# A change to a kernel

A Trainium2 kernel in raw Bass. Each change is traced through the code before it is run; then its result is given, and at the end why.

## The inputs

From the reference program:

~~~python
D_MODEL = 1024
BATCH = 1
SEQ = 256
DEPTH = 2
HEAD_DIM = 64
N_HEADS_MOBA = 4
N_HEADS_FOX = 4
N_HEADS_MLA = 4
N_HEADS_DIL = 4
W_MOBA = N_HEADS_MOBA * HEAD_DIM
W_FOX = N_HEADS_FOX * HEAD_DIM
W_DIL = N_HEADS_DIL * HEAD_DIM
MOBA_BLOCK = 256
MOBA_TOPK = 3
MOBA_Q_CHUNK = 64
Q_BLOCK = 128
MLA_Q_RANK = 192
MLA_KV_RANK = 128
MLA_NOPE_DIM = 64
MLA_ROPE_DIM = 32
MLA_V_DIM = 64
MLA_Q_UP = N_HEADS_MLA * (MLA_NOPE_DIM + MLA_ROPE_DIM)
MLA_KV_UP = N_HEADS_MLA * (MLA_NOPE_DIM + MLA_V_DIM)
W_MLA = N_HEADS_MLA * MLA_V_DIM
DILATED_CONFIGS = ((128, 1), (512, 4), (2048, 16))
ROPE_THETA = 10000.0
RMS_EPS = 1e-6
D_FF = -(-8 * D_MODEL // (3 * 256)) * 256
IN_SIZES = (3 * W_MOBA, 3 * W_FOX, N_HEADS_FOX, MLA_Q_RANK, MLA_KV_RANK, MLA_ROPE_DIM, 3 * W_DIL)
D_IN = 3 * W_MOBA + 3 * W_FOX + N_HEADS_FOX + MLA_Q_RANK + MLA_KV_RANK + MLA_ROPE_DIM + 3 * W_DIL
MIX_WIDTH = W_MOBA + W_FOX + W_MLA + W_DIL
CHUNK = 64
D_FF_2 = 2816
CONV_W = D_MODEL
CONV_K = 3
def setup_inputs(seed=0):
    out = dict(first_inputs(seed))
    for name, value in second_inputs(seed + 1).items():
        if name != "x":
            out[name + "_2"] = value
    return out
def setup_inputs(seed=0):
    import zlib
    import numpy as np
    out = dict(_drawn_inputs(seed))
    spreads = {}
    factors = {'g_mla_q': 8.0,
     'g_mla_kv': 5.022,
     'ffn1_post_2': 3.288,
     'b_gate_2': 26.604,
     'b_pool_group_2': 8.0,
     'pool_scale_2': 2.949,
     'ffn2_pre_2': 2.682,
     'ffn2_post_2': 3.986}
    for name, (base, spread) in spreads.items():
        noise = np.random.default_rng([zlib.crc32(name.encode()), seed]).standard_normal(out[name].shape)
        drawn = base * np.exp(spread * noise) if base else spread * noise
        out[name] = __import__('jax').numpy.asarray(drawn.astype(out[name].dtype))
    for name, factor in factors.items():
        out[name] = (out[name] * factor).astype(out[name].dtype)
    return out
~~~

## The kernel

This version passes the check below. Parts that the changes do not touch are left out, as marked.

~~~python
from contextlib import ExitStack
import numpy as np
import concourse.bass as bass
from concourse import mybir
F32 = mybir.dt.float32
F32R = mybir.dt.float32r
BF16 = mybir.dt.bfloat16
I32 = mybir.dt.int32
ALU = mybir.AluOpType
ACT = mybir.ActivationFunctionType
AX_X = mybir.AxisListType.X
P = 128
S = 256
# ... lines 14 to 17 left out
NJ = DFF // FC
LAYERS = 2
H = 4
HD = 64
# ... lines 22 to 26 left out
NEG = 1.0e30
ROPE_THETA = 10000.0
# ... lines 29 to 33 left out
W, R = 4, 3
UNIT = 2048
LAT0, MQ0, MV, DQ0, UPS, DV, FQ0, FV = 0, 2, 4, 5, 7, 8, 9, 11
# ... lines 37 to 75 left out
M0, M1, D0, D1, L0, F0, L1, F1 = range(8)
# ... lines 77 to 79 left out
def build(nc, A, out):
    with ExitStack() as ctx:
        def sb(name, shape, dt=F32):
            return ctx.enter_context(nc.sbuf_tensor(name, shape, dt))
        def sem(name):
            return ctx.enter_context(nc.semaphore(name))
        def two(name):
            return [sem(f"{name}{t}") for t in range(2)]
        Dp = ctx.enter_context(nc.psum_tensor("Dp", [P, 2048], F32))
        Gp = ctx.enter_context(nc.psum_tensor("Gp", [P, 1024], F32))
        Tp = ctx.enter_context(nc.psum_tensor("Tp", [P, 1024], F32))
# ... lines 91 to 94 left out
        def T(b, n=512, p=P):
            return Tp[0:p, b * 512:b * 512 + n]
# ... lines 97 to 116 left out
        ident = sb("ident", [P, P])
        prm = sb("prm", [P, 160])
        st = sb("st", [P, 81])
        sm = sb("sm", [P, 4, 32])
        causal = sb("causal", [P, S])
        dilm = sb("dilm", [P, S])
        dilc = sb("dilc", [P, S])
        upper = sb("upper", [P, 2, P])
        band = sb("band", [P, 4, 384])
        posi = sb("posi", [P, 2], I32)
        cosh = sb("cosh", [P, 2, 32])
        sinh = sb("sinh", [P, 2, 32])
        cosr = sb("cosr", [P, 2, 16])
        sinr = sb("sinr", [P, 2, 16])
        Z = sb("Z", [P, 10968])
        half = st[:, 0:2]
# ... lines 133 to 171 left out
        freq = Z[:, 2248:2280]
        red = Z[:, 2304:2368].rearrange("p (t d) -> p t d", t=2)
        cred = Z[:, 2368:2432].rearrange("p (t d) -> p t d", t=2)
        ang = Z[:, 2432:2496].rearrange("p (t d) -> p t d", t=2)
        trn = Z[:, 2496:2560].rearrange("p (t d) -> p t d", t=2)
        posf = Z[:, 2560:2562]
        rows_a, rows_b = Z[:, 2600:2728], Z[0:32, 2728:2856]
        dist = Z[:, 3000:3256].bitcast(I32)
        back = Z[:, 4296:4552].bitcast(I32)
        low = Z[:, 3256:3512].bitcast(I32)
        ok = Z[:, 3512:3768]
# ... lines 183 to 192 left out
        bgate = Z[:, 8192:10240]
        loaded = [sem(f"loaded{i}") for i in range(R)]
# ... lines 195 to 204 stand in the diff
        x_out = sem("x_out")
        y_c0, ysq, ygd = two("y_c0"), two("ysq"), two("ygd")
        ysum, yrs, xr = two("ysum"), two("yrs"), two("xr")
        xt, gn, ahi, alo = two("xt"), two("gn"), two("ahi"), two("alo")
        xsq, xsum, xrs = two("xsq"), two("xsum"), two("xrs")
        silu, fm, tf, fhi, flo = two("silu"), two("fm"), two("tf"), two("fhi"), two("flo")
        lat_out, pfree, kvo = two("lat_out"), two("pfree"), two("kvo")
# ... lines 212 to 216 left out
        fg_dve, fg_act, fg_sum, cum_put = sem("fg_dve"), sem("fg_act"), sem("fg_sum"), sem("cum_put")
        qk_t, q_out, k_out = sem("qk_t"), sem("q_out"), sem("k_out")
        s_done, masked, maxed, neg_max = sem("s_done"), sem("masked"), sem("maxed"), sem("neg_max")
        p_ready, dil_p, dil_s, recd = sem("p_ready"), sem("dil_p"), sem("dil_s"), sem("recd")
        p_turned, pT_act, pT_dve = sem("p_turned"), sem("pT_act"), sem("pT_dve")
        o_done, o_norm, o_turned, o_hi, o_lo = (sem("o_done"), sem("o_norm"), sem("o_turned"), sem("o_hi"),
                                                sem("o_lo"))
        z_act, z_dve, sig = two("z_act"), two("z_dve"), two("sig")
        pooled, d_hi, d_lo = sem("pooled"), sem("d_hi"), sem("d_lo")
        yp_f, yp_hi, yp_lo = sem("yp_f"), sem("yp_hi"), sem("yp_lo")
        u_turned, u_out, tap0, taps = sem("u_turned"), sem("u_out"), sem("tap0"), sem("taps")
        b_turned, conv, cv_hi, cv_lo = sem("b_turned"), sem("conv"), sem("cv_hi"), sem("cv_lo")
# ... lines 229 to 288 left out
        def o_turn_bank(n):
            if n == L0:
                return T(1, 256)
            return G(1, 256) if n == F1 else T(0, 256)
# ... lines 293 to 295 left out
            return sum(1 + ITEM[m][1] for m in range(n))
        block = ctx.enter_context(nc.Block())
# ... lines 298 to 311 stand in the diff
                r = raw[g % R][:, 0:4 * n].rearrange("p (k n) -> p k n", k=4)
                put(g, [(r[:, 2 * e:2 * e + 2, :], w[l, :, 4 * h + 2 * e:4 * h + 2 * e + 2, c0:c0 + n])
                        for e in range(2)])
            def all_rows(g, w, l, c0):
                r = raw[g % R][:, :].rearrange("p (k n) -> p k n", k=NK)
# ... lines 317 to 381 left out
            for t in range(2):
                for c in range(2):
                    sp.wait_ge(xr[t], 2 * STAGES - 1 + c)
                    sp.dma_start(ov[:, t, 512 * c:512 * c + 512], x[:, t, 512 * c:512 * c + 512]).then_inc(x_out, 16)
# ... lines 386 to 396 stand in the diff
                pool.wait_ge(xsum[t], s + 1)
                pool.tensor_tensor(rsx[:, t:t + 1], tx[:, t:t + 1], half[:, 0:1], ALU.pow).then_inc(xrs[t], 1)
            def y_rstd(t, s):
                eps = EPS * (4.0 if s in HALVED else 1.0)
                pool.wait_ge(ysq[t], 2 * s + 1)
                pool.tensor_scalar(ssy[:, 2 * t:2 * t + 1], ssy[:, 2 * t:2 * t + 1], eps, None, ALU.add
# ... lines 403 to 408 left out
                pool.tensor_tensor(rsy[:, t:t + 1], sy[:, t:t + 1], half[:, 0:1], ALU.pow).then_inc(yrs[t], 1)
            def lat_rstd(t, l):
                pool.wait_ge(lsq[t], 2 * l + 2)
                pool.tensor_scalar(ssm[:, 2 * t:2 * t + 2], ssm[:, 2 * t:2 * t + 2], EPS, None, ALU.add
                                   ).then_inc(lsum[t], 1)
                pool.wait_ge(lsum[t], l + 1)
                pool.tensor_tensor(rsm[:, 2 * t:2 * t + 2], ssm[:, 2 * t:2 * t + 2], half, ALU.pow
                                   ).then_inc(lrs[t], 1)
            def augment(t, l):
                pool.memset(zf[t][:, 0, :, HD + 1:HD + 2], 1.0)
# ... lines 419 to 438 stand in the diff
                for dst, n in ((gmla[:, 0:QR], "g_mla_q"), (gmla[:, QR:QR + KVR], "g_mla_kv"),
                               (bfor[:, :], "b_forget")):
                    pool.dma_start(dst, A[n][l].partition_broadcast(P)).then_inc(gmla_in, 16)
                lat_rstd(0, l)
                x_rstd(1, s)
                pool.dma_start(gp[0][:, :], A["g_post_mix"][l].partition_broadcast(P)).then_inc(gains_in[0], 16)
                pool.dma_start(gp[1][:, :], A["g_post_ffn"][l].partition_broadcast(P)).then_inc(gains_in[0], 16)
# ... lines 446 to 455 left out
                if l == 0:
                    pool.iota(bback, pattern=[[1, S]], base=0, channel_multiplier=-1).then_inc(iotas, 1)
                    pool.iota(bcount, pattern=[[1, S]], base=1, channel_multiplier=0).then_inc(iotas, 1)
                for t in range(2):
                    y_rstd(t, s)
            for l in range(LAYERS):
# ... lines 462 to 464 left out
                for j, n in enumerate(("ffn1_post_2", "mix_post_2", "ffn2_post_2")):
                    pool.dma_start(gp[j][:, :], A[n][l].partition_broadcast(P)).then_inc(gains_in[1], 16)
# ... lines 467 to 471 left out
                pool.dma_start(bgate, A["b_gate_2"][l].partition_broadcast(P)).then_inc(bgate_in, 16)
# ... lines 473 to 480 left out
        def _(act):
            act.dma_start(rows_a[0:16, :], A["g_pre_mix"].rearrange("l (k p) -> (l k) p", p=P)).then_inc(first_par, 16)
            act.dma_start(posi[:, :], A["positions"].rearrange("a (t p) -> p (a t)", p=P),
                          allow_slow_non_contiguous=True).then_inc(pos_loaded, 16)
            def cast(g, c0, n, rows=P):
# ... lines 486 to 492 stand in the diff
                    if l:
                        act.wait_ge(pg_done, 4 * l[0] + 4)
# ... lines 495 to 499 left out
                elif g == base1(l[0]) + UPS:
                    cast(g, 0, 512)
# ... lines 502 to 507 stand in the diff
                elif g == base1(l[0]) + UPS:
                    cast(g, 512, 768, QRH)
                else:
                    cast(g, 2 * LAT, 2 * LAT)
            def refill(freed):
                g = freed + W
                if g <= LAST:
                    hi_a(g)
                    hi_b(g)
# ... lines 517 to 526 left out
                                     ).then_inc(ysq[t], 1)
            def turned_hi(t, c, s):
                act.wait_ge(gn[t], 2 * s + c + 1)
# ... lines 530 to 536 stand in the diff
                                     accum_out=ssx[:, t:t + 1]).then_inc(xsq[t], 1)
            def boundary(s, last, after_squares, after_refill, first_eviction):
                square_y(0, 0, s, last)
# ... lines 540 to 585 left out
                    ffn_step(1, F, k - 2, g0)
                    refill(g0 + k - 2)
# ... lines 588 to 604 stand in the diff
            def latents(t, l):
                act.wait_ge(xrs[t], s_mix1(l) + 1)
                act.wait_ge(done[t], used(base1(l) + LAT0 + 1))
                nc.scalar.activation(ZL(t), D(t, 1, LAT), ACT.Copy, scale=rsx[:, t:t + 1]).then_inc(lat_out[t], 1)
                act.wait_ge(lat_out[t], l + 1)
                for j, (c0, n) in enumerate(((H, QR), (H + QR, KVR))):
                    nc.scalar.activation(lat_junk[:, 2 * t + j, 0:n], ZL(t, c0, n), ACT.Square, scale=float(n) ** -0.5,
                                         accum_out=ssm[:, 2 * t + j:2 * t + j + 1]).then_inc(lsq[t], 1)
            def latents_hi(t, l):
                act.wait_ge(lt[t], l + 1)
                nc.scalar.activation(b_hi[0:QRH, 5:7, tile(t)], T(1, 256, QRH).rearrange("p (k s) -> p k s", k=2),
                                     ACT.Copy).then_inc(lhi[t], 1)
                nc.scalar.activation(b_hi[:, 7, tile(t)], T(1)[:, 256:384], ACT.Copy).then_inc(lhi[t], 1)
            def ups(t, l):
# ... lines 619 to 621 left out
                nc.scalar.activation(vm[:, t, :, :], kv[:, :, 1, :], ACT.Copy).then_inc(kvo[t], 1)
                nc.scalar.activation(zq[:, t, :, :], D(t, 0, 384).rearrange("p (h d) -> p h d", h=H), ACT.Copy
                                     ).then_inc(pfree[t], 1)
            def values_moba(t, l):
                mix1_eviction(t, 2, l, ZM(t, 512, 256), D(t, 0, 256))
# ... lines 627 to 632 left out
            def q_turned(n, l):
                dq = pick(n)[0]
                act.wait_ge(qk_t, 16 * l + 2 * n + 1)
                nc.scalar.activation(qT[0:dq], T(0, 512, dq).rearrange("p (h s) -> p h s", h=H), ACT.Copy
                                     ).then_inc(q_out, 1)
# ... lines 638 to 644 left out
            def p_out(n, l):
# ... lines 646 to 651 left out
                nc.scalar.activation(pT[0], src.rearrange("p (h s) -> p h s", h=H), ACT.Copy).then_inc(pT_act, 1)
            def heads_hi(n, l):
# ... lines 654 to 656 left out
                nc.scalar.activation(b_hi[:, c:c + 2, tile(t)], o_turn_bank(n).rearrange("p (k s) -> p k s", k=2),
                                     ACT.Copy).then_inc(o_hi, 1)
# ... lines 659 to 669 stand in the diff
                nc.scalar.activation(fg[3], fg[4], ACT.Ln).then_inc(fg_act, 1)
                refill(b + 2)
                softmax(M0, l)
                latents_hi(1, l)
                refill(b + 3)
                p_out(M0, l)
# ... lines 676 to 726 left out
            def mix2_eviction(t, q, i, l, dst):
# ... lines 728 to 731 left out
                nc.scalar.activation(dst, D(t, q % 2), ACT.Copy, scale=rsx[:, t:t + 1]).then_inc(z_act[t], 1)
            def mixing2(l):
# ... lines 734 to 744 left out
                def u_copy(i):
                    act.wait_ge(u_turned, 4 * l + i + 1)
                    t, c = divmod(i, 2)
                    nc.scalar.activation(quad(cols_of(ZE), c, t), by4(quarter_bank(i)), ACT.Copy).then_inc(u_out, 1)
# ... lines 749 to 757 left out
                def gated_hi(t, c):
                    act.wait_ge(gt[t], 2 * l + c + 1)
                    nc.scalar.activation(quad(b_hi, c, t), by4(turn_bank(t, c)), ACT.Copy).then_inc(ghi[t], 1)
# ... lines 761 to 801 left out
                for k in range(NK):
                    nc.scalar.activation(cols_of(ZA)[:, k, :], cols_of(ZE)[:, k, :], ACT.Copy,
                                         scale=prm[:, 80 + 24 * l + 16 + k:80 + 24 * l + 17 + k]).then_inc(tap0, 1)
# ... lines 805 to 830 left out
                gated_hi(1, 1)
                refill(b + 33)
# ... lines 833 to 850 stand in the diff
                g0 = b + FFN1
                boundary(s, g0 - 1, *hooks, lambda: ffn_step(0, f_1(l), 1, g0))
                swiglu(f_1(l), g0)
                if l + 1 < LAYERS:
                    end_of_ffn(s_ffn1(l), f_1(l), g0, lambda: latents(0, l + 1))
# ... lines 856 to 866 left out
        def _(dve):
# ... lines 868 to 872 left out
            def lo(g, e):
                dve.wait_ge(hi_done, 2 * g + e + 1)
                if any(g == base1(l) + UPS for l in range(LAYERS)):
                    if e == 0:
                        low_part(g, 0, 512)
                    else:
                        low_part(g, 512, 768, QRH)
                elif any(g in (base1(l), base1(l) + 1) for l in range(LAYERS)):
                    low_part(g, 2 * LAT * e, 2 * LAT)
                else:
                    low_part(g, 1024 * e, 1024)
            def refill(freed):
                for e in range(2):
                    if freed + W <= LAST:
                        lo(freed + W, e)
# ... lines 888 to 914 left out
            def gained(t, c, s):
                dve.wait_ge(xt[t], 2 * s + c + 1)
                if t == 1:
                    dve.wait_ge(alo[0], 2 * s + c + 1)
                elif s:
                    dve.wait_ge(alo[1], 2 * s - 1 + c)
                g0 = gain_col(s) + 4 * c
                V.tensor_tensor(by4(stage[:, c, :]), by4(turn_bank(t, c)),
                                prm[:, g0:g0 + 4].unsqueeze(2).broadcast_to([P, 4, P]), ALU.mult).then_inc(gn[t], 1)
            def turned_lo(t, c, s):
                dve.wait_ge(ahi[t], 2 * s + c + 1)
                V.tensor_tensor(quad(a_lo, c, t), by4(stage[:, c, :]), quad(a_hi, c, t).bitcast(F32), ALU.subtract
                                ).then_inc(alo[t], 1)
# ... lines 928 to 982 left out
            def nothing():
                pass
# ... lines 985 to 1034 stand in the diff
                for j, dil in enumerate((4, 16)):
                    V.tensor_scalar(low, dist, dil - 1, None, ALU.bitwise_and).then_inc(mask_step, 1)
                    dve.wait_ge(mask_step, 3 + 3 * j)
                    V.tensor_scalar(dilm[:, :], low, 0.0, None, ALU.is_equal).then_inc(mask_step, 1)
                    dve.wait_ge(mask_step, 4 + 3 * j)
                    V.tensor_tensor(dilc[:, :], dilc[:, :], dilm[:, :], ALU.add).then_inc(mask_step, 1)
                    dve.wait_ge(mask_step, 5 + 3 * j)
# ... lines 1042 to 1053 stand in the diff
                V.tensor_scalar(bw2[:, 0:P], bcount[:, 0:P], float(w), None, ALU.min).then_inc(band_step, 1)
                dve.wait_ge(band_step, n + 3)
# ... lines 1056 to 1060 left out
                V.tensor_scalar(band[:, g, S:384], bw1[:, 0:P], 1.0 / w, None, ALU.mult).then_inc(band_step, 1)
                dve.wait_ge(band_step, n + 7)
                V.tensor_tensor(band[:, g, 0:P], band[:, g, 0:P], ident[:, :], ALU.subtract).then_inc(band_step, 1)
# ... lines 1064 to 1066 left out
            def bands(k):
                if k == 5:
                    dve.wait_ge(iotas, 3)
                    V.tensor_scalar(bw0, bback, 0.0, None, ALU.is_ge).then_inc(band_step, 1)
# ... lines 1071 to 1079 left out
            def latent_key_rope(t, l):
                kr = ZL(t, H + QR + KVR, ROPE_D).rearrange("p (e d) -> p e d", e=2)
                if l == 0 and t == 0:
                    dve.wait_ge(tab_act, 4)
# ... lines 1084 to 1090 left out
                V.tensor_tensor(zk[:, t, :, HD:HD + 16], heads(kr_tmp[:, t, 0, 16:32]), heads(kr_tmp[:, t, 1, 0:16]),
                                ALU.subtract).then_inc(kr_rope[t], 1)
                V.tensor_tensor(zk[:, t, :, HD + 16:HD + 32], heads(kr_tmp[:, t, 1, 16:32]),
                                heads(kr_tmp[:, t, 0, 0:16]), ALU.add).then_inc(kr_rope[t], 1)
            def latent_query_rope(t, l):
# ... lines 1096 to 1105 left out
                V.tensor_tensor(q[:, :, 0, :], q[:, :, 0, :], w[:, :, 1, :], ALU.subtract).then_inc(q_rope[t], 1)
                V.tensor_tensor(q[:, :, 1, :], q[:, :, 1, :], w[:, :, 0, :], ALU.add).then_inc(q_rope[t], 1)
            def latents_lo(t, l):
                dve.wait_ge(lhi[t], 2 * l + 2)
                V.tensor_tensor(b_lo[0:QRH, 5:7, tile(t)], T(1, 256, QRH).rearrange("p (k s) -> p k s", k=2),
                                b_hi[0:QRH, 5:7, tile(t)].bitcast(F32), ALU.subtract).then_inc(llo[t], 1)
                V.tensor_tensor(b_lo[:, 7, tile(t)], T(1)[:, 256:384], b_hi[:, 7, tile(t)].bitcast(F32), ALU.subtract
                                ).then_inc(llo[t], 1)
            def rotate(t, l, unit, i, dst, turned):
# ... lines 1115 to 1128 left out
                V.tensor_tensor(v[:, :, 0, :], v[:, :, 0, :], w[:, :, 1, :], ALU.subtract).then_inc(turned, 1)
                V.tensor_tensor(v[:, :, 1, :], v[:, :, 1, :], w[:, :, 0, :], ALU.add).then_inc(turned, 1)
            def rotate_moba(t, l):
                rotate(t, l, MQ0 + 1, 1, ZM(t, 0, 512), rope_m[t])
# ... lines 1133 to 1144 left out
            def forget_b(l):
                dve.wait_ge(fg_act, 2 * l + 1)
                V.tensor_scalar(fg[4], fg[2], 1.0, None, ALU.add).then_inc(fg_dve, 1)
            def forget_c(l):
# ... lines 1149 to 1151 left out
                V.tensor_tensor(fg[0], fg[1], fg[3], ALU.subtract).then_inc(fg_dve, 1)
            def forget_sums(l):
                dve.wait_ge(fg_sum, l + 1)
                cum = T(0, 8).rearrange("p (t h) -> p t h", t=2)
                V.tensor_scalar(cumq, cum, HD ** 0.5, None, ALU.mult).then_inc(cum_put, 1)
                V.tensor_scalar(cumk, cum, -HD ** 0.5, None, ALU.mult).then_inc(cum_put, 1)
            def k_turned(n, l):
# ... lines 1159 to 1161 left out
                V.tensor_copy(kT[0:dq, :, tile(t)], T(1, 512, dq).rearrange("p (h s) -> p h s", h=H)
                              ).then_inc(k_out, 1)
            def mask(n, l):
                _, scale, m, _ = pick(n)
# ... lines 1166 to 1171 stand in the diff
                V.scalar_tensor_tensor(out=probs[t], in0=score_view(n), scalar=scale,
                                       in1=m[:, S - nk:S].unsqueeze(1).broadcast_to([P, H, nk]),
                                       op0=ALU.mult, op1=ALU.add).then_inc(masked, 1)
# ... lines 1175 to 1186 left out
            def dil_sums(n, l):
                dve.wait_ge(dil_p, 2 * l + ITEM[n][1] + 1)
                V.tensor_reduce(sums(n), probs[ITEM[n][1]], AX_X, ALU.add).then_inc(dil_s, 1)
# ... lines 1190 to 1197 left out
            def normalise(n, l):
# ... lines 1199 to 1202 left out
                V.tensor_tensor(o_buf(n).rearrange("p (h d) -> p h d", h=H),
                                value_bank(n).rearrange("p (h d) -> p h d", h=H),
                                rec(n).unsqueeze(2).broadcast_to([P, H, HD]), ALU.mult).then_inc(o_norm, 1)
            def heads_lo(n, l):
# ... lines 1207 to 1209 left out
                V.tensor_tensor(b_lo[:, c:c + 2, tile(t)], o_turn_bank(n).rearrange("p (k s) -> p k s", k=2),
                                b_hi[:, c:c + 2, tile(t)].bitcast(F32), ALU.subtract).then_inc(o_lo, 1)
            def mixing1(l):
# ... lines 1213 to 1221 stand in the diff
                forget_b(l)
                latents_norm(1, l)
                latent_key_rope(1, l)
                mask(M0, l)
                maxima(M0, l)
# ... lines 1227 to 1312 left out
            def gate_eviction(t, i, l):
# ... lines 1314 to 1318 left out
                V.scalar_tensor_tensor(out=rows_of(ZB if i < 2 else ZE, t, i % 2), in0=D(t, i % 2),
                                       scalar=rsx[:, t:t + 1], in1=bgate[:, 512 * i:512 * i + 512],
                                       op0=ALU.mult, op1=ALU.add).then_inc(z_dve[t], 1)
            def d_low(g, l):
                dve.wait_ge(d_hi, 4 * l + g + 1)
                V.tensor_tensor(b_lo[:, 2 * g:2 * g + 2, :], quarter_bank(g).rearrange("p (k s) -> p k s", k=2),
                                b_hi[:, 2 * g:2 * g + 2, :].bitcast(F32), ALU.subtract).then_inc(d_lo, 1)
# ... lines 1326 to 1335 left out
            def pool_low(g, l):
                dve.wait_ge(yp_hi, 4 * l + g + 1)
                V.tensor_tensor(b_lo[:, 2 * g:2 * g + 2, :], stage[:, g % 2, :].rearrange("p (k s) -> p k s", k=2),
                                b_hi[:, 2 * g:2 * g + 2, :].bitcast(F32), ALU.subtract).then_inc(yp_lo, 1)
            def conv_tap(s, ks, l):
# ... lines 1341 to 1344 left out
                for k in ks:
                    tap = 80 + 24 * l + 8 * (2 - s) + k
                    V.scalar_tensor_tensor(out=dst[:, k, s:S], in0=src[:, k, 0:S - s], scalar=prm[:, tap:tap + 1],
                                           in1=dst[:, k, s:S], op0=ALU.mult, op1=ALU.add).then_inc(taps, 1)
# ... lines 1349 to 1354 left out
            def conv_low(c, l):
                dve.wait_ge(cv_hi, 2 * l + c + 1)
                V.tensor_tensor(a_lo[:, 4 * c:4 * c + 4, :], cols_of(ZA)[:, 4 * c:4 * c + 4, :],
                                a_hi[:, 4 * c:4 * c + 4, :].bitcast(F32), ALU.subtract).then_inc(cv_lo, 1)
# ... lines 1359 to 1363 left out
            def conv_gated(t, c, l):
# ... lines 1365 to 1369 left out
                V.tensor_tensor(v, v, rows_of(ZE, t, c), ALU.add).then_inc(gated[t], 1)
# ... lines 1371 to 1374 left out
            def mixing2(l):
# ... lines 1376 to 1443 left out
                conv_gated(1, 1, l)
                refill(b + 32)
# ... lines 1446 to 1456 stand in the diff
                boundary(s, g0 - 1, *hooks, lambda: mult(0, f_1(l), 0))
                swiglu(f_1(l), g0, bands if l == 0 else None)
# ... lines 1459 to 1471 left out
        def _(pe):
            mm = nc.tensor.matmul
            def three(o, hi, lo, wh, wl, start, stop):
                mm(o, hi, wh, start=start, stop=False, skip_group_check=True)
                mm(o, hi, wl, start=False, stop=False, skip_group_check=True)
                return mm(o, lo, wh, start=False, stop=stop, skip_group_check=True)
            def split_ready(t, g, e):
                if t == 0:
# ... lines 1480 to 1486 stand in the diff
                    ins = nc.tensor.transpose(turn_bank(t, c)[:, P * k:P * k + P],
                                              x[:, t, 512 * c + P * k:512 * c + P * k + P], ident[:, :])
                ins.then_inc(xt[t], 1)
            def turn_x_both(t, s):
                turn_x(t, s, 0)
                turn_x(t, s, 1)
# ... lines 1493 to 1512 left out
            def swiglu(s, F, g0, end_of_0):
# ... lines 1514 to 1524 left out
                def down(t, j, middle=None):
                    g = g0 + dn_unit(j)
                    hi, lo = f_buf(j, t)
# ... lines 1528 to 1537 left out
                def last_down(t):
                    g = g0 + dn_unit(NJ - 1)
                    hi, lo = f_buf(NJ - 1, t)
# ... lines 1541 to 1577 left out
            def mixing1(l):
                s, b = s_mix1(l), base1(l)
                def latent_half(t, h, middle=None):
                    turned_x_ready(t, s, h)
                    half_rows(t, b + LAT0 + h, h, D(t, 1, LAT), LAT, a_hi, a_lo, middle)
                def chunk(t, u, h, i):
                    if h == 0 and i > 1:
                        pe.wait_ge(pfree[t], 7 * l + i - 1)
                    half_rows(t, b + u + h, h, D(t, 0), 512, a_hi, a_lo)
                def values_chunk(t, u, i):
                    pe.wait_ge(pfree[t], 7 * l + i - 1)
                    all_rows(t, b + u, D(t, 0, 256))
                def ups(t):
# ... lines 1591 to 1598 left out
                    if t == 0:
                        pe.wait_ge(masked, 8 * l + M0 + 1)
                    else:
                        pe.wait_ge(o_norm, 8 * l + D0 + 1)
                    ins = three(D(t, 1), b_hi[:, 7, tile(t)], b_lo[:, 7, tile(t)], whi[g % W][:, 0:512],
                                wlo[g % W][:, 0:512], True, True)
                    ins.then_inc(done[t], 1)
                def turn_latents(t):
                    pe.wait_ge(lnorm[t], 2 * l + 2)
                    for k in range(2):
                        nc.tensor.transpose(T(1, 512, QRH)[:, P * k:P * k + P], ZL(t, H + QRH * k, QRH), ident[:, :])
# ... lines 1610 to 1615 stand in the diff
                def turn_qk(n):
                    kind, t = ITEM[n]
                    dq = pick(n)[0]
                    for e, of in ((0, q_of), (1, k_of)):
                        for h in range(H):
                            ins = nc.tensor.transpose(T(e, 512, dq)[:, P * h:P * h + P], of(kind, t, h), ident[:, :])
# ... lines 1622 to 1658 left out
                def out_part(t, u, n, first, last, middle=None):
# ... lines 1660 to 1672 left out
                            if middle is not None:
                                middle()
# ... lines 1675 to 1700 stand in the diff
                turn_latents(1)
                chunk(1, MQ0, 1, 1)
                pe.wait_ge(cum_put, 2 * l + 2)
                turn_p(M0)
                chunk(0, DQ0, 1, 3)
                values(M0)
# ... lines 1707 to 1714 left out
                pe.wait_ge(o_lo, 8 * l + M0 + 1)
# ... lines 1716 to 1795 left out
            def mixing2(l):
# ... lines 1797 to 1926 left out
                step(1, 35, lambda: turn_x_both(0, s + 1))
                step(1, 36)
            pe.wait_ge(con, 2)
# ... lines 1930 to 1937 stand in the diff
            for l in range(LAYERS):
                swiglu(s_f21(l), f_21(l), base2(l), next_turn(s_f21(l)))
                mixing2(l)
                swiglu(s_f22(l), f_22(l), mixer2(l) + 37, next_turn(s_f22(l)))
_INS = ["x", "positions", "w_in", "b_forget", "g_mla_q", "w_mla_q_up", "g_mla_kv", "w_mla_kv_up", "w_out",
        "g_pre_mix", "g_post_mix", "w_gate", "w_up", "w_down", "g_pre_ffn", "g_post_ffn", "ffn1_pre_2",
# ... lines 1944 to 1959 left out
~~~

## The check

Each version is built for the chip and then run in the instruction-level simulator with its race detector on. The run must end, and the outputs must be finite and agree with the reference within bounds. A version can fail by a data race, a semaphore race, a deadlock, NaN or inf, wrong values, a read of memory that it has not written, or a refusal by the build. The simulator fills memory that was never written with NaN and refuses most reads of bytes that still belong to an earlier tile. The race detector takes semaphore waits and drains, with what follows from them, as order. Queue order serves between TensorE's matmuls and transposes, except in the row-tile case below; on another engine it does not order a compute instruction's write after an earlier compute instruction's read, whatever the distance. It also counts as data races, when nothing orders them, two engines on one PSUM bank and 32-partition quadrant, reads included; two matmuls from different row tiles of one tiling mode into one bank and quadrant; and two Pool instructions in which different Q7 cores both read or both write the same 16 partitions, the cores being counted from each operand's start partition. A wait on an engine's compute instruction covers its earlier compute instructions. Most reads of SBUF or PSUM bytes last written under another tensor's name are refused, padding included.

## Change 1, to the kernel above

~~~diff
--- before.py
+++ after.py
@@ -195,10 +195,12 @@
         hi_done, split_done = sem("hi_done"), sem("split_done")
         done = two("done")
         pg_done = sem("pg_done")
-        x_loaded = two("x_loaded")
+        x_loaded = [two(f"x_loaded{t}") for t in range(2)]
+        first_loaded = sem("first_loaded")
         first_par, par_loaded, pos_loaded = sem("first_par"), sem("par_loaded"), sem("pos_loaded")
         con, par_turned, par_ready = sem("con"), sem("par_turned"), sem("par_ready")
         tab, tab_act = sem("tab"), sem("tab_act")
+        tri = sem("tri")
         iotas, mask_step, band_step = sem("iotas"), sem("mask_step"), sem("band_step")
         gains_in = [sem("gains_in1"), sem("gains_in2")]
         gmla_in, bgate_in = sem("gmla_in"), sem("bgate_in")
@@ -298,14 +300,22 @@
         @block.sync
         def _(sp):
             xin = A["x"].rearrange("a (t p) d -> p (a t) d", p=P)
-            sp.dma_start(x[:, 0, :], xin[:, 0, :]).then_inc(x_loaded[0], 16)
+            def x_half(t, c):
+                cs = slice(512 * c, 512 * c + 512)
+                sp.dma_start(x[:, t, cs], xin[:, t, cs]).then_inc(x_loaded[t][c], 16)
+            x_half(0, 0)
             def put(g, parts):
                 if g >= R:
                     sp.wait_ge(split_done, 2 * (g - R) + 2)
+                if g == 0:
+                    sp.dma_start(*parts[0]).then_inc(first_loaded, 16)
+                    sp.dma_start(*parts[1]).then_inc(loaded[0], 16)
+                    x_half(1, 0)
+                    x_half(0, 1)
+                    x_half(1, 1)
+                    return
                 for dst, src in parts:
                     sp.dma_start(dst, src).then_inc(loaded[g % R], 16)
-                if g == 0:
-                    sp.dma_start(x[:, 1, :], xin[:, 1, :]).then_inc(x_loaded[1], 16)
             def rows(w):
                 return w.rearrange("l (k p) n -> l p k n", p=P)
             def half_rows(g, w, l, h, c0, n):
@@ -386,11 +396,60 @@
             sp.wait_ge(x_out, 64)
         @block.gpsimd
         def _(pool):
+            pool.iota(dist, pattern=[[-1, S]], base=P, channel_multiplier=1).then_inc(iotas, 1)
             pool.memset(ident[:, :], 0.0).then_inc(con, 1)
             pool.wait_ge(con, 1)
             pool.affine_select(out=ident[:, :], in_=ident[:, :], compare_op=ALU.not_equal, fill=1.0,
                                base=0, pattern=[[-1, P]], channel_multiplier=1).then_inc(con, 1)
             pool.memset(half[:, 0:2], -0.5).then_inc(con, 1)
+            f = np.float32(ROPE_THETA) ** (-np.arange(0, HD, 2, dtype=np.float32) / np.float32(HD))
+            for j in range(32):
+                ins = pool.memset(freq[:, j:j + 1], float(f[j]))
+            ins.then_inc(con, 1)
+            pool.wait_ge(pos_loaded, 16)
+            pool.tensor_copy(posf, posi[:, :]).then_inc(tab, 1)
+            pool.wait_ge(con, 4)
+            pool.wait_ge(tab, 1)
+            pool.tensor_tensor(ang, freq.unsqueeze(1).broadcast_to([P, 2, 32]),
+                               posf.unsqueeze(2).broadcast_to([P, 2, 32]), ALU.mult).then_inc(tab, 1)
+            pool.wait_ge(tab, 2)
+            magic = 1.5 * 2.0 ** 23
+            pool.tensor_scalar(trn, ang, 1.0 / (2 * np.pi), magic, ALU.mult, ALU.add).then_inc(tab, 1)
+            pool.wait_ge(tab, 3)
+            pool.tensor_scalar(trn, trn, magic, None, ALU.subtract).then_inc(tab, 1)
+            c1 = 6.28125
+            c2 = float(np.float32(int((2 * np.pi - c1) * 2 ** 20) / 2 ** 20))
+            c3 = 2 * np.pi - c1 - c2
+            for j, cc in enumerate((c1, c2, c3)):
+                pool.wait_ge(tab, 4 + 2 * j)
+                pool.tensor_scalar(red, trn, -cc, None, ALU.mult).then_inc(tab, 1)
+                pool.wait_ge(tab, 5 + 2 * j)
+                pool.tensor_tensor(ang, ang, red, ALU.add).then_inc(tab, 1)
+            pool.wait_ge(tab, 10)
+            lim = float(np.nextafter(np.float32(np.pi), np.float32(0)))
+            pool.tensor_scalar(red, ang, lim, -lim, ALU.min, ALU.max).then_inc(tab, 1)
+            pool.wait_ge(tab, 11)
+            pool.tensor_scalar(cred, red, 0.0, 2.0, ALU.min, ALU.mult).then_inc(tab, 1)
+            pool.wait_ge(tab, 12)
+            pool.tensor_tensor(cred, cred, red, ALU.subtract).then_inc(tab, 1)
+            pool.wait_ge(tab, 13)
+            pool.tensor_scalar(cred, cred, float(np.pi / 2), None, ALU.add).then_inc(tab, 1)
+            pool.memset(causal[:, :], 0.0).then_inc(tri, 1)
+            pool.memset(upper[:, :, :], 1.0).then_inc(tri, 1)
+            pool.wait_ge(tri, 2)
+            pool.affine_select(out=causal[:, :], in_=causal[:, :], compare_op=ALU.is_ge, fill=-NEG,
+                               base=P, pattern=[[-1, S]], channel_multiplier=1).then_inc(tri, 1)
+            pool.affine_select(out=upper[:, 0, :], in_=upper[:, 0, :], compare_op=ALU.is_ge, fill=0.0,
+                               base=0, pattern=[[1, P]], channel_multiplier=-1).then_inc(tri, 1)
+            for j, n in enumerate(("ffn1_pre_2", "g_pre_ffn", "mix_pre_2", "ffn2_pre_2")):
+                pool.dma_start(rows_a[16 * j + 16:16 * j + 32, :],
+                               A[n].rearrange("l (k p) -> (l k) p", p=P)).then_inc(par_loaded, 16)
+            pool.dma_start(rows_a[80:128, :], A["conv_w_2"].rearrange("l c (k p) -> (l c k) p", p=P)
+                           ).then_inc(par_loaded, 16)
+            pool.dma_start(rows_b[0:16, :], A["b_pool_group_2"].rearrange("l g (k p) -> (l g k) p", p=P)
+                           ).then_inc(par_loaded, 16)
+            pool.dma_start(rows_b[16:32, :], A["pool_scale_2"].rearrange("l (k p) -> (l k) p", p=P)
+                           ).then_inc(par_loaded, 16)
             def x_rstd(t, s):
                 pool.wait_ge(xsq[t], s + 1)
                 pool.tensor_scalar(tx[:, t:t + 1], ssx[:, t:t + 1], EPS, None, ALU.add).then_inc(xsum[t], 1)
@@ -419,20 +478,6 @@
                 pool.memset(zf[t][:, 1, :, HD:HD + 1], 1.0)
                 pool.tensor_copy(zf[t][:, 0, :, HD:HD + 1], cumq[:, t, :].unsqueeze(2))
                 pool.tensor_copy(zf[t][:, 1, :, HD + 1:HD + 2], cumk[:, t, :].unsqueeze(2)).then_inc(aug[t], 1)
-            for j, n in enumerate(("ffn1_pre_2", "g_pre_ffn", "mix_pre_2", "ffn2_pre_2")):
-                pool.dma_start(rows_a[16 * j + 16:16 * j + 32, :],
-                               A[n].rearrange("l (k p) -> (l k) p", p=P)).then_inc(par_loaded, 16)
-            pool.dma_start(rows_a[80:128, :], A["conv_w_2"].rearrange("l c (k p) -> (l c k) p", p=P)
-                           ).then_inc(par_loaded, 16)
-            pool.dma_start(rows_b[0:16, :], A["b_pool_group_2"].rearrange("l g (k p) -> (l g k) p", p=P)
-                           ).then_inc(par_loaded, 16)
-            pool.dma_start(rows_b[16:32, :], A["pool_scale_2"].rearrange("l (k p) -> (l k) p", p=P)
-                           ).then_inc(par_loaded, 16)
-            f = np.float32(ROPE_THETA) ** (-np.arange(0, HD, 2, dtype=np.float32) / np.float32(HD))
-            for j in range(32):
-                ins = pool.memset(freq[:, j:j + 1], float(f[j]))
-            ins.then_inc(con, 1)
-            pool.iota(dist, pattern=[[-1, S]], base=P, channel_multiplier=1).then_inc(iotas, 1)
             for l in range(LAYERS):
                 s = s_mix1(l)
                 x_rstd(0, s)
@@ -486,7 +531,10 @@
                 return nc.scalar.activation(whi[g % W][0:rows, c0:c0 + n], raw[g % R][0:rows, c0:c0 + n], ACT.Copy
                                             ).then_inc(hi_done, 1)
             def hi_a(g):
-                act.wait_ge(loaded[g % R], 32 * (g // R + 1))
+                if g == 0:
+                    act.wait_ge(first_loaded, 16)
+                else:
+                    act.wait_ge(loaded[g % R], 32 * (g // R + 1) - (16 if g % R == 0 else 0))
                 if g >= W:
                     freed = g - W
                     l = [l for l in range(LAYERS) if mixer2(l) + PG == freed]
@@ -502,6 +550,8 @@
                 else:
                     cast(g, 0, 2 * LAT)
             def hi_b(g):
+                if g == 0:
+                    act.wait_ge(loaded[0], 16)
                 l = [l for l in range(LAYERS) if g in (base1(l) + LAT0, base1(l) + LAT0 + 1, base1(l) + UPS)]
                 if not l:
                     cast(g, 1024, 1024)
@@ -530,7 +580,8 @@
                 nc.scalar.activation(quad(a_hi, c, t), by4(stage[:, c, :]), ACT.Copy).then_inc(ahi[t], 1)
             def square_x(t, s):
                 if s == 0:
-                    act.wait_ge(x_loaded[t], 16)
+                    for c in range(2):
+                        act.wait_ge(x_loaded[t][c], 16)
                 else:
                     act.wait_ge(xr[t], 2 * s)
                 nc.scalar.activation(xjunk[:, DM * t:DM * t + DM], x[:, t, :], ACT.Square, scale=1.0 / 32,
@@ -588,17 +639,30 @@
             def end_of_ffn(s, F, g0, first_eviction):
                 boundary(s, g0 + NFFN - 1, lambda: ffn_step(1, F, NFFN - 3, g0),
                          lambda: ffn_step(1, F, NFFN - 2, g0), first_eviction)
+            act.wait_ge(con, 3)
+            nc.scalar.activation(st[:, 80:81], half[:, 0:1], ACT.Sin)
             hi_a(0)
             turned_hi(0, 0, 0)
             hi_b(0)
+            turned_hi(1, 0, 0)
             turned_hi(0, 1, 0)
             hi_a(1)
             hi_b(1)
-            turned_hi(1, 0, 0)
             turned_hi(1, 1, 0)
             square_x(0, 0)
+            square_x(1, 0)
             hi_a(2)
             hi_b(2)
+            def rotary_tables():
+                act.wait_ge(tab, 14)
+                nc.scalar.activation(sinh[:, :, :], red, ACT.Sin).then_inc(tab_act, 1)
+                nc.scalar.activation(cosh[:, :, :], cred, ACT.Sin).then_inc(tab_act, 1)
+                act.wait_ge(tab_act, 2)
+                even = "p t (d e) -> p t d e"
+                nc.scalar.activation(sinr[:, :, :], sinh[:, :, :].rearrange(even, e=2)[:, :, :, 0], ACT.Copy
+                                     ).then_inc(tab_act, 1)
+                nc.scalar.activation(cosr[:, :, :], cosh[:, :, :].rearrange(even, e=2)[:, :, :, 0], ACT.Copy
+                                     ).then_inc(tab_act, 1)
             def mix1_eviction(t, i, l, dst, src):
                 act.wait_ge(done[t], used(base1(l) + (1, 3, 4, 6, 7, 8, 10, 11)[i]))
                 nc.scalar.activation(dst, src, ACT.Copy, scale=rsx[:, t:t + 1]).then_inc(pfree[t], 1)
@@ -659,11 +723,16 @@
             def mixing1(l):
                 b = base1(l)
                 refill(b + 0)
-                latents(1, l)
+                if l:
+                    latents(1, l)
                 latents_hi(0, l)
                 refill(b + 1)
-                values_moba(0, l)
-                q_turned(M0, l)
+                if l:
+                    values_moba(0, l)
+                    q_turned(M0, l)
+                else:
+                    q_turned(M0, l)
+                    values_moba(0, l)
                 act.wait_ge(fg_dve, 5 * l + 2)
                 nc.scalar.activation(fg[2], fg[1], ACT.Exp, scale=-1.0).then_inc(fg_act, 1)
                 act.wait_ge(fg_dve, 5 * l + 3)
@@ -833,18 +902,10 @@
             def nothing():
                 pass
             latents(0, 0)
-            square_x(1, 0)
             hi_a(3)
             hi_b(3)
-            act.wait_ge(tab, 10)
-            nc.scalar.activation(sinh[:, :, :], red, ACT.Sin).then_inc(tab_act, 1)
-            nc.scalar.activation(cosh[:, :, :], cred, ACT.Sin).then_inc(tab_act, 1)
-            act.wait_ge(tab_act, 2)
-            even = "p t (d e) -> p t d e"
-            nc.scalar.activation(sinr[:, :, :], sinh[:, :, :].rearrange(even, e=2)[:, :, :, 0], ACT.Copy
-                                 ).then_inc(tab_act, 1)
-            nc.scalar.activation(cosr[:, :, :], cosh[:, :, :].rearrange(even, e=2)[:, :, :, 0], ACT.Copy
-                                 ).then_inc(tab_act, 1)
+            rotary_tables()
+            latents(1, 0)
             for l in range(LAYERS):
                 s, b = s_mix1(l), base1(l)
                 hooks = mixing1(l)
@@ -985,50 +1046,7 @@
             def end_of_ffn(s, F, g0, first_eviction):
                 boundary(s, g0 + NFFN - 1, nothing, lambda: ffn_step(1, F, NFFN - 3),
                          lambda: ffn_step(1, F, NFFN - 2), first_eviction)
-            dve.wait_ge(par_turned, 1)
-            V.tensor_copy(prm[:, 0:16], T(1, 16)).then_inc(par_ready, 1)
-            dve.wait_ge(par_ready, 1)
-            gained(0, 0, 0)
-            gained(0, 1, 0)
-            lo(0, 0)
-            turned_lo(0, 0, 0)
-            turned_lo(0, 1, 0)
-            lo(0, 1)
-            gained(1, 0, 0)
-            gained(1, 1, 0)
-            lo(1, 0)
-            lo(1, 1)
-            turned_lo(1, 0, 0)
-            turned_lo(1, 1, 0)
-            lo(2, 0)
-            lo(2, 1)
-            dve.wait_ge(pos_loaded, 16)
-            dve.wait_ge(con, 4)
-            V.tensor_copy(posf, posi[:, :]).then_inc(tab, 1)
-            dve.wait_ge(tab, 1)
-            V.tensor_tensor(ang, freq.unsqueeze(1).broadcast_to([P, 2, 32]),
-                            posf.unsqueeze(2).broadcast_to([P, 2, 32]), ALU.mult).then_inc(tab, 1)
-            dve.wait_ge(tab, 2)
-            magic = 1.5 * 2.0 ** 23
-            V.tensor_scalar(trn, ang, 1.0 / (2 * np.pi), magic, ALU.mult, ALU.add).then_inc(tab, 1)
-            dve.wait_ge(tab, 3)
-            V.tensor_scalar(trn, trn, magic, None, ALU.subtract).then_inc(tab, 1)
-            c1 = 6.28125
-            c2 = float(np.float32(int((2 * np.pi - c1) * 2 ** 20) / 2 ** 20))
-            c3 = 2 * np.pi - c1 - c2
-            for j, cc in enumerate((c1, c2, c3)):
-                dve.wait_ge(tab, 4 + j)
-                V.scalar_tensor_tensor(out=ang, in0=trn, scalar=-cc, in1=ang, op0=ALU.mult, op1=ALU.add
-                                       ).then_inc(tab, 1)
-            dve.wait_ge(tab, 7)
-            lim = float(np.nextafter(np.float32(np.pi), np.float32(0)))
-            V.tensor_scalar(red, ang, lim, -lim, ALU.min, ALU.max).then_inc(tab, 1)
-            dve.wait_ge(tab, 8)
-            V.scalar_tensor_tensor(out=cred, in0=red, scalar=-1.0, in1=red, op0=ALU.mult, op1=ALU.max
-                                   ).then_inc(tab, 1)
-            dve.wait_ge(tab, 9)
-            V.tensor_scalar(cred, cred, -1.0, float(np.pi / 2), ALU.mult, ALU.add).then_inc(tab, 1)
-            def masks():
+            def dilated_masks():
                 dve.wait_ge(iotas, 1)
                 V.tensor_scalar(ok, dist, 0.0, None, ALU.is_ge).then_inc(mask_step, 1)
                 V.tensor_scalar(dilc[:, :], dist, float(P), None, ALU.is_le).then_inc(mask_step, 1)
@@ -1042,12 +1060,27 @@
                 V.tensor_tensor(dilc[:, :], dilc[:, :], ok, ALU.mult).then_inc(mask_step, 1)
                 dve.wait_ge(mask_step, 9)
                 V.tensor_scalar(dilm[:, :], dilc[:, :], 1.0, -1.0, ALU.min, ALU.add).then_inc(mask_step, 1)
-                V.tensor_scalar(causal[:, :], ok, NEG, -NEG, ALU.mult, ALU.add).then_inc(mask_step, 1)
+                dve.wait_ge(mask_step, 10)
+                V.tensor_scalar(dilm[:, :], dilm[:, :], NEG, None, ALU.mult).then_inc(mask_step, 1)
                 dve.wait_ge(mask_step, 11)
-                V.tensor_scalar(dilm[:, :], dilm[:, :], NEG, None, ALU.mult).then_inc(mask_step, 1)
-                V.memset(upper[:, 1, :], 1.0).then_inc(mask_step, 1)
-                V.tensor_scalar(upper[:, 0, :], dist[:, P:S], 0.0, None, ALU.is_le).then_inc(mask_step, 1)
-                dve.wait_ge(mask_step, 14)
+            dilated_masks()
+            dve.wait_ge(par_turned, 1)
+            V.tensor_copy(prm[:, 0:16], T(1, 16)).then_inc(par_ready, 1)
+            dve.wait_ge(par_ready, 1)
+            gained(0, 0, 0)
+            lo(0, 0)
+            turned_lo(0, 0, 0)
+            lo(0, 1)
+            gained(1, 0, 0)
+            gained(0, 1, 0)
+            turned_lo(1, 0, 0)
+            turned_lo(0, 1, 0)
+            gained(1, 1, 0)
+            lo(1, 0)
+            lo(1, 1)
+            turned_lo(1, 1, 0)
+            lo(2, 0)
+            lo(2, 1)
             def pooling_band(g):
                 w, n = WINDOWS[g], 8 * g
                 V.tensor_scalar(bw1, bback, float(w), None, ALU.is_lt).then_inc(band_step, 1)
@@ -1166,6 +1199,8 @@
                 t = ITEM[n][1]
                 nk = P * (t + 1)
                 dve.wait_ge(s_done, 8 * l + n + 1)
+                if l == 0 and n == M0:
+                    dve.wait_ge(tri, 4)
                 earlier = [i for i in range(n) if ITEM[i][1] == t]
                 if earlier:
                     dve.wait_ge(p_turned, 12 * l + turned_before(earlier[-1] + 1))
@@ -1213,9 +1248,15 @@
                 b = base1(l)
                 latents_norm(0, l)
                 latent_key_rope(0, l)
-                refill(b + 0)
-                rotate_moba(0, l)
-                latents_lo(0, l)
+                if l:
+                    refill(b + 0)
+                    rotate_moba(0, l)
+                    latents_lo(0, l)
+                else:
+                    lo(b + W, 0)
+                    rotate_moba(0, l)
+                    latents_lo(0, l)
+                    lo(b + W, 1)
                 forget_a(l)
                 refill(b + 1)
                 k_turned(M0, l)
@@ -1446,11 +1487,10 @@
                 gated_lo(1, 0, l)
                 gated_lo(1, 1, l)
                 refill(b + 33)
+            lo(3, 0)
+            lo(3, 1)
             dve.wait_ge(par_turned, 2)
             V.tensor_copy(prm[:, 16:160], T(0)[:, 16:160]).then_inc(par_ready, 1)
-            lo(3, 0)
-            lo(3, 1)
-            masks()
             for l in range(LAYERS):
                 s, g0 = s_mix1(l), base1(l) + FFN1
                 hooks = mixing1(l)
@@ -1480,7 +1520,7 @@
                     pe.wait_ge(split_done, 2 * g + e + 1)
             def turn_x(t, s, c):
                 if s == 0:
-                    pe.wait_ge(x_loaded[t], 16)
+                    pe.wait_ge(x_loaded[t][c], 16)
                 else:
                     pe.wait_ge(xr[t], 2 * s - 1 + c)
                 for k in range(4):
@@ -1610,6 +1650,8 @@
                     nc.tensor.transpose(T(1)[:, 256:384], ZL(t, H + QR, KVR), ident[:, :]).then_inc(lt[t], 1)
                 def forget_sums():
                     pe.wait_ge(fg_dve, 5 * l + 5)
+                if l == 0:
+                    pe.wait_ge(tri, 4)
                     mm(T(0)[:, 0:4], upper[:, 0, :], fg[0][:, 0, :], start=True, stop=True)
                     mm(T(0)[:, 4:8], upper[:, 1, :], fg[0][:, 0, :], start=True, stop=False)
                     mm(T(0)[:, 4:8], upper[:, 0, :], fg[0][:, 1, :], start=False, stop=True).then_inc(fg_sum, 1)
@@ -1675,26 +1717,35 @@
                     ins.then_inc(done[t], 1)
                 latent_half(0, 0)
                 if l == 0:
-                    turn_x_both(1, s)
+                    turn_x(0, 0, 1)
+                    turn_x(1, 0, 1)
+                    latent_half(1, 0)
                     latent_half(0, 1)
+                    latent_half(1, 1)
+                    chunk(0, MQ0, 0, 1)
+                    pe.wait_ge(par_loaded, 7 * 16)
+                    nc.tensor.transpose(T(0, 128), rows_a, ident[:, :])
+                    nc.tensor.transpose(T(0)[:, 128:160], rows_b, ident[0:32, 0:32]).then_inc(par_turned, 1)
+                    chunk(0, MQ0, 1, 1)
+                    turn_latents(0)
+                    chunk(1, MQ0, 0, 1)
+                    pe.wait_ge(par_ready, 2)
                 else:
                     latent_half(0, 1)
                     turn_x_both(1, s)
-                chunk(0, MQ0, 0, 1)
-                if l == 0:
-                    pe.wait_ge(par_loaded, 7 * 16)
-                    nc.tensor.transpose(T(0, 128), rows_a, ident[:, :])
-                    nc.tensor.transpose(T(0)[:, 128:160], rows_b, ident[0:32, 0:32]).then_inc(par_turned, 1)
-                latent_half(1, 0)
-                chunk(0, MQ0, 1, 1)
-                latent_half(1, 1)
-                turn_latents(0)
-                values_chunk(0, MV, 2)
+                    chunk(0, MQ0, 0, 1)
+                    latent_half(1, 0)
+                    chunk(0, MQ0, 1, 1)
+                    latent_half(1, 1)
+                    turn_latents(0)
+                    values_chunk(0, MV, 2)
                 pe.wait_ge(rope_m[0], 3 * l + 3)
                 pe.wait_ge(llo[0], 2 * l + 2)
-                pe.wait_ge(par_ready, 2)
                 turn_qk(M0)
-                chunk(1, MQ0, 0, 1)
+                if l == 0:
+                    values_chunk(0, MV, 2)
+                else:
+                    chunk(1, MQ0, 0, 1)
                 scores(M0)
                 chunk(0, DQ0, 0, 3)
                 forget_sums()
@@ -1930,8 +1981,8 @@
             pe.wait_ge(first_par, 16)
             nc.tensor.transpose(T(1, 16), rows_a[0:16, :], ident[0:16, 0:16]).then_inc(par_turned, 1)
             turn_x(0, 0, 0)
-            turn_x(0, 0, 1)
             pe.wait_ge(par_ready, 1)
+            turn_x(1, 0, 0)
             for l in range(LAYERS):
                 mixing1(l)
                 swiglu(s_ffn1(l), f_1(l), base1(l) + FFN1, next_turn(s_ffn1(l)))
~~~

### Trace

1. The hunks in order.
   - Semaphores: `x_loaded` becomes two by two; `first_loaded` and `tri` are new.
   - SP: x goes in by halves; unit 0 signals `first_loaded` and `loaded[0]` separately.
   - Pool: iota first; rotary work on `posf, ang, trn, red, cred`; builds `causal` and `upper`; parameter DMAs move later.
   - ACT: `hi_a`/`hi_b` waits change, `square_x` waits on two halves, a Sin goes into `st[:, 80:81]`, the tables move into `rotary_tables`, and layer 0 is reordered.
   - DVE: rotary code is removed, the masks shrink and move first, the first gains are reordered, `mask` waits on `tri`, and unit 4's split is interleaved.
   - PE: `turn_x` waits per half, an `if l == 0` is added at `forget_sums`, layer 0 is reordered, and the tail prologue changes.

2. Do the unit 0 counts close? `first_loaded` receives 16 from part 0 and `loaded[0]` receives 16 from part 1. `hi_a(0)` waits for the first and `hi_b(0)` for the second. For g=3, `32 * (3 // 3 + 1) - 16` = 48, and 16 + 32 = 48. For g=6 it is 80, and 48 + 32 = 80. For g=4, slot 1, it is 64. A reuse of slot 0 is gated by `split_done`, so the 16s do not mix. Each has its own semaphore where two DMAs could fill one count, as the Trainium skill's DMA page asks.

3. Are the x halves covered? `turn_x(t, 0, c)` reads only columns 512c to 512c+511 and waits for `x_loaded[t][c]` 16. `square_x` reads the full row and waits for both. Covered.

4. Does the Pool chain on `tab` count correctly? Copy gives 1, ang 2, trn 3, trn 4. The loop for j=0 waits 4, gives 5, waits 5, gives 6; j=1 ends at 8; j=2 waits 8 and 9 and ends at 10. Then red 11, cred 12, 13, 14. ACT waits 14. `con` runs 1 (memset), 2 (select), 3 (half), 4 (freq), and the product waits for 4. The value is right: 2·min(r,0) − r = −|r|, plus π/2. All operands are in SBUF, legal for Pool, and each same-engine reader has a wait.

5. ACT's early Sin reads `half[:, 0:1]`. The third `con` increment is the memset of `half`, and the wait is for 3. The output column 80 lies inside `[P, 81]`. Closed.

6. `tri`: two memsets give 2, Pool waits 2, and the two selects give 4. The causal test 128 + p − s ≥ 0 gives fill −1e30 elsewhere, which matches dist = 128 + p − s. The upper test s − p ≥ 0 keeps 1. `mask(M0, 0)` waits for 4 before reading `causal`. Closed.

7. `mask_step`: 2 after `ok` and `dilc`; j=0 gives 3, 4, 5; j=1 gives 6, 7, 8; the product gives 9; `dilm` gives 10 and then, after wait 10, 11. The final wait is 11. No count is missing.

8. Does the `if` at `forget_sums` sit inside the function? The printed lines are:
   `def forget_sums():` at 16 spaces, `pe.wait_ge(fg_dve, 5 * l + 5)` at 20, `if l == 0:` at 16, `pe.wait_ge(tri, 4)` at 20, then the three `mm(T(0)...` at 20. The `if` is level with the `def`, so it ends the function. The function keeps only the wait. The three matmuls are the body of the `if`, together with the `tri` wait.

9. Layer 0 by hand. PE runs `turn_x(0, 0, 0)`, waits `par_ready` 1, runs `turn_x(1, 0, 0)`, and enters `mixing1(0)`. While the helpers are being defined, the `if` body is emitted: wait `tri` 4, then a matmul with moving operand `fg[0][:, 0, :]`. This stands before `latent_half(0, 0)`.

10. Has anything written `fg[0]` by then? The printed writer is `forget_c`: `V.tensor_tensor(fg[0], fg[1], fg[3], ALU.subtract).then_inc(fg_dve, 1)`. It needs `fg[3]`, which ACT writes by Ln after `fg_dve` and Exp steps inside `mixing1`. Before that, ACT runs `latents(0, 0)`, which waits `done[0]`, raised by PE's latent matmuls. Those matmuls come later in PE's own program than the early ones. So on every schedule `fg[0]` is not yet produced. The declaration of `fg` is in left-out lines, but no printed prologue write names it.

11. Could the early wait itself block? `tri` depends only on Pool's prologue, with `pos_loaded` and `con`, none of which waits for PE. The wait passes and the matmul executes, reading bytes never written, which hold NaN.

12. Is the same matmul also a bank conflict? It writes `T(0)`, Tp bank 0, just after `turn_x(1, 0, 0)`, and nothing makes it wait for DVE's `gained(1, 0, 0)`. If `turn_bank(1, 0)` is that bank, the access is unordered as well; the Trainium skill's PSUM page gives such a collision as an error. The definition of `turn_bank` is left out, so this stays possible only.

13. What does layer 0's later call do? `forget_sums()` waits `fg_dve` 5 and multiplies nothing. DVE's `fg_sum` wait of 1 was met early, so it would scale whatever `T(0)` then holds.

14. Layer 1: `l == 0` is false, so no matmul is emitted and `fg_sum` stays at 1. DVE runs `dve.wait_ge(fg_sum, l + 1)`, that is 2, for ever. PE in turn waits `cum_put` 4. That is a certain hang, though well after step 9.

15. The other reorderings, briefly. `lo(b + W, 0)` and `lo(b + W, 1)` are unit 4's two halves, and `refill(b + 0)` covered the same unit. The new order needs only `hi_done` 9 and 10. PE's `par_ready` 2 needs DVE's copy after `lo(3, 1)`, fed by `par_turned` 2, which is issued before it. No cycle in printed lines.

16. Weighing. The dedented `if` removes the sums from layer 1, a certain hang later, and may give a bank race. Met first, and on every schedule, is the early matmul's read of `fg[0]` before any writer. The forecast is a failure by a read of unwritten memory, with NaN from it as the near alternative.

Verdict before the run: it reads memory that it has not written, or goes out of bounds (chance of passing: 2 in 100).

### Result

The version failed with a data race.

~~~text
PsumBankConflict: PSUM bank conflict (core 0): PE WRITE(Tp) and the earlier DVE READ(Tp) both use PSUM bank 6, partitions 0-31, and nothing orders them: the earlier instruction is DVE instruction #13 and engine PE is only synchronized with DVE instructions through #12.
Prior Instruction I-3778 : DVE TensorTensor wait:S[xt0]>=1 out=[dt.float32@stage_set:[[1024, 128], [1, 512]]] in=[dt.float32@Tp_set:[[1024, 128], [1, 512]], dt.float32@prm_set:[[160, 128], [1, 4], [0, 128]]] op=AluOpType.mult  update:S[gn0]++1
Current Instruction I-6786 :  PE Matmult wait:S[tri]>=4 out=[dt.float32@Tp_set:[[1024, 128], [1, 4]]] in=[dt.float32@st_set+24:[[81, 128], [1, 4]], dt.float32@upper_set:[[256, 128], [1, 128]]] start_tensor_calc=True stop_tensor_calc=True tile_size=(128, 128) tile_position=(0, 0) 
~~~

## Trying a fix

Step 8 found the dedented `if l == 0:`. I-6786 is its first matmul (`tri` >= 4, `upper`). Step 12 foresaw bank 6, but I-3778 (`xt0` >= 1) is `gained(0, 0, 0)`, DVE #13; `par_ready` 1 orders only through #12. The repair restores the function body.

~~~diff
--- before.py
+++ after.py
@@ -1651,6 +1651,6 @@
                 def forget_sums():
                     pe.wait_ge(fg_dve, 5 * l + 5)
-                if l == 0:
-                    pe.wait_ge(tri, 4)
+                    if l == 0:
+                        pe.wait_ge(tri, 4)
                     mm(T(0)[:, 0:4], upper[:, 0, :], fg[0][:, 0, :], start=True, stop=True)
                     mm(T(0)[:, 4:8], upper[:, 1, :], fg[0][:, 0, :], start=True, stop=False)
~~~

The three matmuls return to `forget_sums`, behind `fg_dve`, and run in both layers, so `fg_sum` reaches 2. Layer 0 alone waits for `tri` 4, which Pool raises without PE. The early write to `T(0)` is gone, and `fg[0]` is written before use. The remaining risk is a second fault in the reordered layer 0, where the bank use rests partly on left-out lines; the printed counts close. Chance of passing: 88 in 100.

The patched version passed the check.

It was not run on a chip. The patch cures the fault: the three matmuls are again the body of `forget_sums`, in both layers, and the `tri` wait stays for layer 0. It gives up no part of the change and adds no order beyond the wait that the change meant to add.

## Why change 1 failed

The deciding rule, in the check and in the Trainium skill's PSUM page, is that two engines on one bank and quadrant need an order. Before the change the matmuls stood behind `pe.wait_ge(fg_dve, 5 * l + 5)`, whose increments come after `gained(0, 0, 0)` on DVE.

Nothing orders the two accesses on a chip either. If they overlap there, the chip raises a collision error and DVE's read can return wrong data.

The trace in hindsight. Steps 8 and 9 found the cause; step 16 ranked the effects wrongly. It put the read of `fg[0]` above the conflict, and step 12 left the conflict "possible only".

Step 12 paired the write with `gained(1, 0, 0)`, and the printed prologue pointed to the other call. `turn_x(0, 0, 0)` is issued before `pe.wait_ge(par_ready, 1)`, although DVE's copy may still be reading `T(1, 16)`, whereas `turn_x(1, 0, 0)` is issued after it. That suggests `T(0)` for the first and likely `T(1)` for the second. DVE's `gained(0, 0, 0)` follows the `par_ready` increment, so PE's wait cannot cover it.

The race and the early read belong to the same instruction, and step 16 assumed without a rule that the read would be reported first. The hang of step 14 recounts correctly (not run alone). The patched version has neither it nor the early matmul.

To carry over. When a guard is added inside a nested helper, compare its indentation with the `def` and find where the following lines now run. For a PSUM write that moves this way, check that its waits cover each other engine's last access to that bank and quadrant before ranking it below a bad read by the same instruction.
